# A change to a kernel

A Trainium2 kernel in raw Bass. Each change is traced through the code before it is run; then its result is given, and at the end why.

## The inputs

From the reference program:

~~~python
D_MODEL = 1024
BATCH = 1
SEQ = 256
DEPTH = 1
SSM_WIDTH = D_MODEL
SSM_GROUP = 16
SSM_GROUPS = SSM_WIDTH // SSM_GROUP
SSM_STATE = 64
SSM_CHUNK = 128
DT_MIN = 1e-3
DT_MAX = 1e-1
HEAD_DIM = 64
HEADS_PER_GROUP = D_MODEL // 128
DILATED_GROUPS = ((128, 1), (512, 4), (2048, 16))
N_DIL = len(DILATED_GROUPS)
ATTN_WIDTH = HEADS_PER_GROUP * HEAD_DIM
QKV_WIDTH = N_DIL * ATTN_WIDTH
ROPE_DIM = HEAD_DIM // 4
ROPE_THETA = 500000.0
Q_BLOCK = 128
NEG_INF = -1e30
EPS = 1e-6
SPLITS = (SSM_WIDTH, SSM_WIDTH, QKV_WIDTH, QKV_WIDTH, QKV_WIDTH, ATTN_WIDTH, D_MODEL, D_MODEL)
IN_WIDTH = sum(SPLITS)
HG_HEADS = 4
HG_DK = 128
HG_DV = 128
HG_WIDTH = HG_HEADS * HG_DK
HG_CHUNK = 64
DA_HEADS = 4
DA_HEAD = 64
DA_VDIM = 2 * DA_HEAD
DA_QK_WIDTH = DA_HEADS * 2 * DA_HEAD
DA_WIDTH = DA_HEADS * DA_VDIM
ROPE_THETA_2 = 10000.0
N_GROUPS = 4
EXPERTS_PER_GROUP = 8
N_EXPERTS = N_GROUPS * EXPERTS_PER_GROUP
TOP_K = 2
D_FF_EXPERT = 512
MOE_BLOCK = 128
def setup_inputs(seed=0):
    out = dict(first_inputs(seed))
    for name, value in second_inputs(seed + 1).items():
        if name != "x":
            out[name + "_2"] = value
    return out
def setup_inputs(seed=0):
    import zlib
    import numpy as np
    out = dict(_drawn_inputs(seed))
    spreads = {}
    factors = {'norm_w': 3.113,
     'lam_re': 200.0,
     'lam_im': 2.731,
     'b_re': 2.885,
     'b_im': 4.164,
     'c_im': 2.961,
     'q_norm_w': 3.795,
     'k_norm_w': 4.434,
     'hg_out_norm_2': 28.88,
     'da_k_norm_2': 15.481,
     'da_out_norm_2': 107.351,
     'b_router_group_2': 29.112,
     'b_router_expert_2': 31.856,
     'norm_mix_2': 2.956,
     'da_q_norm_2': 4.734,
     'norm_moe_2': 7.776}
    for name, (base, spread) in spreads.items():
        noise = np.random.default_rng([zlib.crc32(name.encode()), seed]).standard_normal(out[name].shape)
        drawn = base * np.exp(spread * noise) if base else spread * noise
        out[name] = __import__('jax').numpy.asarray(drawn.astype(out[name].dtype))
    for name, factor in factors.items():
        out[name] = (out[name] * factor).astype(out[name].dtype)
    return out
~~~

## The kernel

This version passes the check below. Parts that the changes do not touch are left out, as marked.

~~~python
import math
from contextlib import ExitStack
import numpy as np
import concourse.bass as bass
from concourse import mybir
F32 = mybir.dt.float32
I32 = mybir.dt.int32
ALU = mybir.AluOpType
ACT = mybir.ActivationFunctionType
AX = mybir.AxisListType
P = 128
T = 256
# ... lines 13 to 25 left out
ATT_TOKENS = np.arange(T).reshape(P, 2).T
CONST_AT = {}
# ... lines 28 to 34 left out
def constants():
    c = np.zeros((P, NCONST), np.float32)
# ... lines 37 to 39 left out
    p = np.arange(P)[:, None]
    put("ident", np.eye(P))
    for i in range(2):
        t, s = ATT_TOKENS[i][:, None], ATT_TOKENS.reshape(1, T)
        own = ATT_TOKENS[i][None, :]
        rows = [(s <= t) & (t - s <= 128), (own <= t) & ((t - own) % 4 == 0), (own <= t) & ((t - own) % 16 == 0)]
        put(f"mask{i}", np.concatenate([np.where(r, 0.0, NEG) for r in rows], 1))
    put("none", 0.0)
    put("causal", np.where(np.arange(P)[None, :] <= p, 0.0, NEG))
    put("tri64", (p % 64) <= np.arange(64)[None, :])
    put("slots", np.arange(1, 33) - PLACE0)
    put("upper", (p <= np.arange(P)[None, :]) - PLACE0 * np.eye(P))
    put("iota", np.arange(16)[None, :])
    put("chunk0", (np.arange(256) % 64 != 0)[None, :])
    put("inv_freq", (np.float32(500000.0) ** (-np.arange(0, 16, 2, dtype=np.float32) / np.float32(16)))[None, :])
    inv = np.float32(10000.0) ** (-np.arange(32, dtype=np.float32) / np.float32(32))
    ang = (p + P * np.arange(2)[None, :]).astype(np.float32)[:, :, None] * inv[None, None, :]
    put("cos2", np.cos(ang.astype(np.float32)).reshape(P, 64))
    put("sin2", np.sin(ang.astype(np.float32)).reshape(P, 64))
    put("halfpi", HALF_PI)
    put("eps", EPS)
    put("folds", np.array([-0.25, -0.5, -HALF_PI])[None, :])
    put("ones", 1.0)
    for n in (4, 8):
        put(f"lower{n}", -2.0 ** -126 * np.tri(n, n, -1).reshape(1, n * n))
# ... lines 65 to 97 left out
NSEM_RING = 8
UNIT = 4096
# ... lines 100 to 112 left out
def ssm_layout(inputs):
    par = np.empty((P, 3, 32), np.float32)
    for n, name in enumerate(("lam_re", "lam_im")):
        par[:, n] = inputs[name][0].reshape(32, 2, 64).transpose(1, 2, 0).reshape(P, 32)
    par[:, 2] = np.broadcast_to(inputs["log_dt"][0].reshape(32, 2, 1), (32, 2, 64)).transpose(1, 2, 0).reshape(P, 32)
    bt = np.zeros((2, 4, 2, 16, 8, 2, 64), np.float32)
    ct = np.zeros((2, 2, 64, 8, 4, 2, 16), np.float32)
    for n, part in enumerate(("re", "im")):
        b = inputs["b_" + part][0].reshape(8, 4, 2, 64, 16)
        c = inputs["c_" + part][0].reshape(8, 4, 2, 16, 64)
# ... lines 123 to 125 left out
    return par.reshape(P, 96), bt.reshape(2, P, 1024), ct.reshape(2, P, 1024)
def qk_columns(inputs):
    gains = np.concatenate([inputs["q_norm_w"][0], inputs["k_norm_w"][0]])
    gains = np.concatenate([np.ones((6, 16), np.float32), gains[:, 16:]], 1)
    return np.concatenate([gains, gains], 1).T
def qk_rows(inputs):
    gains = np.concatenate([inputs["q_norm_w"][0], inputs["k_norm_w"][0]])[:, :16]
    return np.broadcast_to(gains.reshape(1, 96), (P, 96))
def column_layout(inputs):
    return np.concatenate([inputs[name][0].reshape(KD, P).T for name in ("norm_w", "d_skip")], 1)
LAID_OUT = ("positions", "q_norm_w", "k_norm_w", "lam_re", "lam_im", "log_dt", "b_re", "b_im", "c_re", "c_im", "norm_w", "d_skip", "norm_mix_2")
FRONT = ([(f"u{n}", "w_in", W1COLS["u"] + 512 * n, 8) for n in range(2)]
# ... lines 138 to 148 left out
IN_UNITS = ("w_in", "w_glu", "w_ssm_out", "w_attn_out", "w_o", "w_in_2", "w_branch_hg_2", "w_branch_da_2", "w_out_2",
            "w1_2", "w3_2", "w2_2")
def front_units(inputs):
    units = np.empty((len(FRONT), P, UNIT), np.float32)
    for n, (_, name, c0, k) in enumerate(FRONT):
        w = inputs[name][0]
        w = w if c0 is None else w[:, c0:c0 + 512]
        if name == "w_in" and c0 < 1024:
            units[n] = w.reshape(k, P, 4, P).transpose(1, 2, 0, 3).reshape(P, UNIT)
        else:
            units[n] = w.reshape(k, P, -1).transpose(1, 0, 2).reshape(P, UNIT)
    return units
def wo_units(inputs):
    return inputs["w_o"][0].reshape(KD, P, 2, 512).transpose(2, 1, 0, 3).reshape(2, P, UNIT)
def expert_units(inputs):
    units = np.empty((8, 12, P, 4, 2, 512), np.float32)
    for m, name in enumerate(("w1_2", "w3_2")):
        w = inputs[name][0].reshape(8, 4, 4, 2, P, 512).transpose(0, 2, 4, 1, 3, 5)
        for half in range(2):
            units[:, 4 * half + 2 * m:4 * half + 2 * m + 2] = w[:, 2 * half:2 * half + 2]
# ... lines 169 to 175 stand in the diff
    with stack:
        def sb(name, shape, dt=F32):
            return stack.enter_context(nc.sbuf_tensor(name, shape, dt))
        def sem(name):
            return stack.enter_context(nc.semaphore(name))
        mem = sb("mem", [P, 6 * UNIT + 22528])
        ring = mem[:, 0:NSEM_RING * UNIT].rearrange("p (s n) -> p s n", s=NSEM_RING)
        area = mem[:, 6 * UNIT:]
        xres = sb("xres", [P, TT, D])
        xn = sb("xn", [P, TT, D])
        hT = sb("hT", [P, KD, T])
        con = sb("con", [P, NCONST])
        small = sb("small", [P, 972])
        psum = stack.enter_context(nc.psum_tensor("psum", [P, 8, 512], F32))
        banks = [psum[:, i, :] for i in range(8)]
        def C(name):
            a, w = CONST_AT[name]
            return con[:, a:a + w]
        ident = C("ident")
        halfpi, eps = C("halfpi"), C("eps")
        quarter_off, half_off, halfpi_off = (C("folds")[:, n:n + 1] for n in range(3))
        def carve(start, sizes):
            got, at = [], start
            for n in sizes:
                got.append(area[:, at:at + n])
                at += n
            assert at <= 22528, at
# ... lines 203 to 205 left out
        order = {u[0]: i for i, u in enumerate(FRONT)}
# ... lines 207 to 210 left out
        def load_unit(sp, n):
# ... lines 212 to 214 left out
            sp.dma_start(ring[:, s, :], A["front"][n]).then_inc(slot_loaded[s], 16)
        def unit_ready(pe, name):
# ... lines 217 to 219 left out
            return ring[:, n % SLOTS_BLOCKS, :].rearrange("p (k n) -> p k n", k=k)
        def project(pe, w, i, dst, lhs, c0=0):
# ... lines 222 to 225 left out
        def project_part(pe, w, i, dst, lhs, ks, c0=0):
            for k in ks:
                ins = pe.matmul(dst, lhs[:, k, P * i:P * i + P], w[:, k, c0:c0 + 512], start=(k == 0), stop=(k == lhs.shape[1] - 1))
            return ins
        def project_att(pe, w, i, dst):
            tokens = hT[:, :, :].rearrange("p k (j r) -> p k r j", r=2)
            for k in range(KD):
                ins = pe.matmul(dst, tokens[:, k, i], w[:, k, :], start=(k == 0), stop=(k == KD - 1))
            return ins
        def project_turned(pe, w, blocks, dst, rhs):
            nk = rhs.shape[1]
            for m in blocks:
                at = T * (m % 2)
                for k in range(nk):
                    ins = pe.matmul(dst[:, at:at + T], w[:, k, P * m:P * m + P], rhs[:, k, :], start=(k == 0), stop=(k == nk - 1))
            return ins
        def project_t(pe, w, m, dst, rhs):
            nk = rhs.shape[1]
            for k in range(nk):
# ... lines 245 to 250 stand in the diff
        FF = 512
        earlier_loads = [len(range(s, n_blocks, SLOTS_BLOCKS)) for s in range(SLOTS_BLOCKS)] + [0] * (NSEM_RING - SLOTS_BLOCKS)
        earlier_loads[4] += 1
        assert 2 * UNITS % NSEM_RING == 0
        AHEAD = UNITS
        IN_RING = {0: 4, 1: 5, 2: 6, 3: 7, 4: 3, 6: 0, 7: 1, 8: 2}
        QUADS = UNITS // 4
        first_loaded = sem("first_loaded")
        PAIR_SLOTS, QUAD_SLOTS = (4, 5, 6, 7, 3, 0), (4, 6, 3)
        pair_loaded, quad_loaded, right_loaded = [slot_loaded[s] for s in PAIR_SLOTS], [slot_loaded[s] for s in QUAD_SLOTS], slot_loaded[1]
        loads_ahead = [n + 1 for n in earlier_loads]
        sixth_sides = [hT[:, :, :].rearrange("p k t -> p (k t)"), area[:, 10240:12288]]
        eleventh, twelfth = area[:, 13312:17408], area[:, 18432:22528]
        sums_ = xn[:, :, :].rearrange("p i n -> p (i n)")
        tenth_parts = [area[:, 12288:13312], con[:, CONST_AT["mask0"][0]:CONST_AT["mask0"][0] + 1024], sums_[:, 0:1024], sums_[:, 1024:2048]]
        sixth_loaded, tenth_loaded, eleventh_loaded, twelfth_loaded = (sem(n) for n in (
            "sixth_loaded", "tenth_loaded", "eleventh_loaded", "twelfth_loaded"))
        def ring_slot(u):
            return u % NSEM_RING
        def load_double(sp, j, group, half):
            s = ring_slot(half * UNITS + 2 * j)
            at = 2 * UNIT * (j % 2)
            sp.dma_start(mem[:, UNIT * s:UNIT * s + 2 * UNIT], A["experts"][group, j // 2, :, at:at + 2 * UNIT]).then_inc(pair_loaded[j], 16)
        def load_quad(sp, j, group, half):
            s = ring_slot(half * UNITS + 4 * j)
            src = A["experts"][bass.ds(group, 1), j].rearrange("g p n -> p (g n)")
            sp.dma_start(mem[:, UNIT * s:UNIT * s + 4 * UNIT], src).then_inc(quad_loaded[j], 16)
        def load_last_two(sp, wait):
            s, last = (ring_slot(UNITS + m) for m in (10, 11))
            src = A["experts"][N_GROUPS - 1, QUADS - 1, :, 2 * UNIT:4 * UNIT]
            wait(10)
# ... lines 282 to 288 stand in the diff
            u = {there: unit for unit, there in IN_RING.items()}[slot]
            sp.dma_start(ring[:, slot, c], ahead_of(u, c)).then_inc(slot_loaded[slot], 16)
        def load_tenth(sp, q):
            sp.dma_start(tenth_parts[q], ahead_of(9, slice(1024 * q, 1024 * q + 1024))).then_inc(tenth_loaded, 16)
        def load_sixth(sp, side):
            sp.dma_start(sixth_sides[side], ahead_of(5, slice(2048 * side, 2048 * side + 2048))).then_inc(sixth_loaded, 16)
        work = mem[:, 4 * UNIT:6 * UNIT]
        phase = work[:, 0:1024].rearrange("p (b n) -> p b n", b=2)
        sin_t = work[:, 1024:2048].rearrange("p (b n) -> p b n", b=2)
        cos_t = work[:, 2048:3072].rearrange("p (b n) -> p b n", b=2)
        tmp_a, tmp_b = work[:, 3584:4096], work[:, 4096:4608]
        rot_re, rot_im = work[:, 4608:5120], work[:, 5120:5632]
        scanned = work[:, 5632:7680].rearrange("p (b a n) -> p b a n", b=2, a=2)
        scan_re, scan_im = scanned[:, :, 0, :], scanned[:, :, 1, :]
        pool_tmp = work[:, 7680:8192]
        uT_, BTr_, BTi_, CTr_, CTi_, fa_, fb_, Hr_, Hi_, ptmp2, qT_, kT_, v_ = carve(
            0, [2048, 1024, 1024, 1024, 1024, 512, 512, 1024, 1024, 512, 3072, 3072, 3072])
        uT = uT_.rearrange("p (j t) -> p j t", j=8)
        BTr, BTi = (b.rearrange("p (j s) -> p j s", j=8) for b in (BTr_, BTi_))
        CTr, CTi = (b.rearrange("p (j s) -> p j s", j=8) for b in (CTr_, CTi_))
# ... lines 309 to 404 left out
        ths_, tha_ = ring[:, 3, 0:2048], ring[:, 3, 2048:4096]
# ... lines 406 to 431 left out
        def first_piece(at, width):
            return A["first"][P * at:P * (at + width)].rearrange("(p n) -> p n", p=P)
        def sync_of_first_layer(sp):
            sp.dma_start(con[:, 0:NCONST1], first_piece(0, NCONST1)).then_inc(con_in, 16)
            for n in range(2):
                sp.dma_start(x_turned[:, 4 * n:4 * n + 4, :], first_piece(NCONST1 + 2048 * n, 1024)).then_inc(xT_in[n], 16)
                sp.dma_start(ring[:, 0, 1024 * n:1024 * n + 1024], first_piece(NCONST1 + 2048 * n + 1024, 1024)).then_inc(u_block_in[n], 16)
            sp.dma_start(ring[:, 0, 2048:4096], first_piece(NCONST1 + 4096, 2048)).then_inc(slot_loaded[0], 16)
            for n, dst in enumerate((BTr_, BTi_)):
# ... lines 441 to 452 left out
            def load(dst, src, **kw):
                sp.dma_start(dst, src, **kw).then_inc(par2_in, 16)
# ... lines 455 to 492 left out
        def scalar_of_first_layer(act):
# ... lines 494 to 508 left out
            def take_u(j):
                pj.to_read(act, PJ_U + j)
                pj.emptied(act.activation(uT[:, j, :], pj.tile(j)[:, 0:256], ACT.Copy), PJ_U + j)
            def folds(pr):
# ... lines 513 to 516 left out
                act.activation(decay[:, b, :, 1:256], bc(mag_c[:, 2 * pr:2 * pr + 2].unsqueeze(2), [P, 2, 255]), ACT.Copy)
# ... lines 518 to 552 left out
            for h in range(STEPS):
# ... lines 554 to 558 left out
                for d in dense_of(h):
# ... lines 560 to 569 left out
                    elif name[:-1] == "v":
# ... lines 571 to 573 left out
                    pj.emptied(act.activation(dst, pj.tile(s)[:, :], ACT.Copy), s)
# ... lines 575 to 584 left out
                    if s is not None and d == dense_of(h)[0]:
# ... lines 586 to 590 left out
                        tq.emptied(act.activation(dst[:, 2 * q:2 * q + 2, :].rearrange("p h t -> p (h t)"), tq.tile(s)[:, :], ACT.Copy,
                                                  scale=qk_col[:, w:w + 1]), s)
            gelu_tanh(1)
            for a in range(ATT_STEPS):
# ... lines 595 to 602 left out
                for w, s in enumerate(att_fills(a)):
                    tp.to_read(act, s)
                    tp.emptied(act.activation(pT[a % 2][:, w], tp.tile(s)[:, :], ACT.Copy), s)
# ... lines 606 to 629 left out
            pj.emptied(act.activation(first_product, pj.tile(PJ_WO)[:, :], ACT.Copy, scale=1.0 / 16), PJ_WO)
            for n, (s, i, c) in enumerate(((2, 0, 0), (4, 1, 1), (5, 0, 1), (6, 1, 0))):
# ... lines 632 to 634 left out
                if n == 2:
                    act.wait_ge(xT2_full, 1)
                    for k in range(4, 8):
                        act.activation(raw2[:, k, :], banks[4 + k // 2][:, 256 * (k % 2):256 * (k % 2) + 256], ACT.Copy,
# ... lines 639 to 642 left out
            act.activation(rows2, banks[2][:, 0:256], ACT.Copy).then_inc(rows2_ready, 1)
        def tensor_of_first_layer(pe):
# ... lines 645 to 652 left out
            def project_u(n, m):
# ... lines 654 to 657 left out
                w = ring[:, n, :].rearrange("p (m k n) -> p m k n", m=4, k=KD)
                s = PJ_U + 4 * n + m
                pj.to_fill(pe, s)
                for k in range(KD):
                    if s == 0:
                        pe.wait_ge(raw_ready, k + 1)
                    elif s == 2:
# ... lines 665 to 667 left out
            def inputs_of_two_pairs(j):
                if j >= 1:
                    pe.wait_ge(bu_free.sem, 2 * j)
                for n, BT in enumerate((BTr, BTi)):
# ... lines 672 to 675 left out
            def outputs_of_two_pairs(j):
# ... lines 677 to 681 left out
                for n, (CT, H) in enumerate(((CTr, Hr), (CTi, Hi))):
# ... lines 683 to 687 left out
            def scores(a):
                if a == 0:
                    pe.wait_ge(bu_free.sem, PAIRS)
                elif a >= 2:
                    pe.wait_ge(s_free.sem, a - 1)
                j, i = heads_and_tile(a)
                for g, at, keys in ((0, 0, slice(0, T)), (1, T, slice(P * i, P * i + P)), (2, T + P, slice(P * i, P * i + P))):
                    for w in range(2):
                        r = slice(64 * w, 64 * w + 64)
                        ins = pe.matmul(banks[4 + 2 * (a % 2) + w][:, at:at + keys.stop - keys.start],
# ... lines 698 to 739 left out
            def turn_p(a):
# ... lines 741 to 743 left out
                for w, s in enumerate(att_fills(a)):
# ... lines 745 to 748 left out
            def weigh_values(a):
# ... lines 750 to 754 left out
                for c, (tile, g) in enumerate(((0, 0), (1, 0), (i, 1), (i, 2))):
# ... lines 756 to 831 left out
        def vector_of_first_layer(dve):
# ... lines 833 to 898 left out
            def rope_angles():
# ... lines 900 to 906 left out
                c2 = float(np.float32(np.round((2 * math.pi - c1) * 2 ** 20) / 2 ** 20))
# ... lines 908 to 920 left out
            def rotate_and_scan(pr):
# ... lines 922 to 942 left out
                for part, (dst, src) in enumerate(((scan_re, rot_re), (scan_im, rot_im))):
                    if part:
                        dve.wait_ge(bu_free.sem, pr + 1)
                    ins = dve.tensor_tensor_scan(out=dst[:, b], data0=decay_[:, 512 * b:512 * b + 512], data1=src, initial=0.0,
# ... lines 947 to 1076 left out
            a11, a12, a21, a22 = (mT[:, k:k + 4, at:at + P] for at in (0, P) for k in (0, 4))
# ... lines 1078 to 1132 left out
        (PJ_HF, PJ_HQ, PJ_DQ, PJ_DK, PJ_HI, PJ_DV, PJ_HOG, PJ_O, PJ_DA, PJ_BHG, PJ_BDA, PJ_WOUT, PJ_END2) = (
            int(n) for n in PJ_END1 + np.cumsum([0, 4, 4, 7, 0, 7, 0, 2, 2, 8, 4, 4, 7]))
        def gate_fill(n):
            return PJ_DA + n
        TP_DK, TP_DQ, TP_KE, TP_ST, TP_DA, TP_DO, TP_R, TP_END2 = (
            int(n) for n in TP_END1 + np.cumsum([0, 2, 2, 2, 1, 10, 2, 4]))
# ... lines 1139 to 1193 left out
        def quarters(eng, left, right):
            return [unit_ready(eng, name)[:, 4 * half:4 * half + 4, :] for name in (left, right) for half in range(2)]
# ... lines 1196 to 1214 left out
        def turned_x(eng, s):
            i, c = QUARTERS_OF_X[s - TP_R]
            dst, src = hT[:, 4 * c:4 * c + 4, P * i:P * i + P], tp.tile(s).rearrange("p (k t) -> p k t", k=4)
            tp.to_read(eng, s)
            if s == TP_R + 3:
                mark(eng.tensor_copy(dst[:, 0:2], src[:, 0:2]), dve3)
                tp.emptied(eng.tensor_copy(dst[:, 2:4], src[:, 2:4]), s)
            else:
                tp.emptied(eng.activation(dst, src, ACT.Copy), s)
        xg_, sel_, selx_, selw_, selT_, th_, act_, hid_, hidT_, y_ = carve(
# ... lines 1225 to 1228 left out
        hidT = hidT_.rearrange("p (k s) -> p k s", k=4)
        misc = area[:, 17408:18376]
        taken = [0]
        def tile3(*shape):
            n = int(np.prod(shape))
# ... lines 1234 to 1236 left out
                ap = ap.rearrange("p (a b) -> p a b", a=shape[0])
            elif len(shape) == 3:
                ap = ap.rearrange("p (a b c) -> p a b c", a=shape[0], b=shape[1])
            return ap
        lg = tile3(2, 36)
        lgg, lge = lg[:, :, 0:4], lg[:, :, 4:36].rearrange("p i (g e) -> p i g e", g=4)
        gmax, gsum, gw = tile3(2), tile3(2), tile3(2)
        gexp, goh, grank = tile3(2, 4), tile3(2, 4), tile3(2, 4)
        gbeaten_, beaten_ = tile3(32), tile3(128)
        gbeaten = gbeaten_.rearrange("p (i e f) -> p i e f", i=2, e=4)
        beaten = beaten_.rearrange("p (i e f) -> p i e f", i=2, e=8)
        prodg_, eg, rank = tile3(64), tile3(2, 8), tile3(2, 8)
        prodg = prodg_.rearrange("p (i g e) -> p i g e", i=2, g=4)
        m1, m2nd, ediff, p1, p2 = (tile3(2) for _ in range(5))
        oh1, oh2, t8, w8 = (tile3(2, 8) for _ in range(4))
        wexp, none_and_chosen, place = tile3(2, 32), tile3(96), tile3(2, 36)
        aexp = none_and_chosen[:, 32:96].rearrange("p (i n) -> p i n", i=2)
        cmax, cnum, warm = tile3(1), tile3(1), tile3(1)
        sweeps = sb("sweeps", [P, 1], I32)
# ... lines 1256 to 1261 stand in the diff
        chosen, places_full, sweeps_ready = sem("chosen"), sem("places_full"), sem("sweeps_ready")
        unit_used = sem("unit_used")
        (sel_ready, selw_ready, gather_full, selT_full, selT_ready, xg_low, xg_high, th_ready, act_ready, hid_ready, hidT_full,
         hidT_ready, y_low, y_high, combined, added, shifted, out_done) = (sem(n) for n in (
             "sel_ready", "selw_ready", "gather_full", "selT_full", "selT_ready", "xg_low", "xg_high", "th_ready", "act_ready",
             "hid_ready", "hidT_full", "hidT_ready", "y_low", "y_high", "combined", "added", "shifted", "out_done"))
        def sweeps_over_groups(eng, group_body, before_sweep=None, after_sweeps=None):
            for half in range(2):
                group_body(half, half, None, half)
            eng.wait_ge(sweeps_ready, 1)
            more = eng.value_load(sweeps[0:1, 0:1], min_val=0, max_val=T // SLOTS - 1)
            with eng.If(more > 0):
                with eng.Fori(0, more) as s:
                    if before_sweep:
                        before_sweep(s)
                    with eng.Fori(0, N_GROUPS - 1, 2) as g:
                        group_body(s * N_GROUPS + g + 2, g, s, 0)
                        group_body(s * N_GROUPS + g + 3, g + 1, s, 1)
                if after_sweeps:
# ... lines 1281 to 1285 left out
            group_body(more * N_GROUPS + N_GROUPS - 1, N_GROUPS - 1, None, 1, last=True)
        def sync_of_experts(sp):
            def free_for(it, m):
                sp.wait_ge(unit_used, it * UNITS + (m - NSEM_RING + 1))
# ... lines 1290 to 1293 left out
            def load_pair(it, g):
                for half in range(2):
                    load_group(it + half, g + half, half)
            for u, loaded in ((0, first_loaded), (1, pair_loaded[0])):
                sp.wait_ge(unit_used, u + 1)
                sp.dma_start(ring[:, ring_slot(UNITS + u), :], A["experts"][1, 0, :, UNIT * u:UNIT * u + UNIT]).then_inc(loaded, 16)
            for j, used in ((1, 4), (2, 8), (3, 9), (4, 14), (5, 16)):
                sp.wait_ge(unit_used, used)
                load_double(sp, j, 1, 1)
            sp.wait_ge(sweeps_ready, 1)
            more = sp.value_load(sweeps[0:1, 0:1], min_val=0, max_val=T // SLOTS - 1)
            with sp.If(more > 0):
                with sp.Fori(0, more) as s:
                    with sp.Fori(0, N_GROUPS - 1, 2) as g:
                        load_pair(s * N_GROUPS + g + 2, g)
            with sp.Fori(2, N_GROUPS - 3, 2) as g:
                load_pair(more * N_GROUPS + g, g)
            load_group(more * N_GROUPS + N_GROUPS - 2, N_GROUPS - 2, 0)
            ending = more * N_GROUPS + N_GROUPS - 1
            load_group(ending, N_GROUPS - 1, 1, QUADS - 1)
# ... lines 1314 to 1323 stand in the diff
            act.activation(gexp, gexp, ACT.Exp)
            act.activation(ediff, ediff, ACT.Exp).then_inc(exp_out3, 1)
            def group(it, g, s, half, last=False):
                act.wait_ge(selT_full, it + 1)
                act.activation(selT_, banks[6][:, 0:256], ACT.Copy).then_inc(selT_ready, 1)
                act.wait_ge(unit_used, it * UNITS + 6)
                act.activation(th_, banks[0], ACT.Tanh, scale=0.5).then_inc(th_ready, 1)
                act.wait_ge(hidT_full, it + 1)
# ... lines 1332 to 1339 stand in the diff
                pe.matmul(banks[6][:, 0:256], ident, con[:, 0:256], start=True, stop=True)
            pe.wait_ge(chosen, 3)
            up, ones = C("upper"), C("ones")
            pe.matmul(banks[5][:, 0:64], up, none_and_chosen[:, 32:96], start=True, stop=False)
            pe.matmul(banks[5][:, 0:64], ones, none_and_chosen[:, 0:64], start=False, stop=True).then_inc(places_full, 1)
            pe.matmul(banks[7][:, 0:32], ones, aexp[:, 0, :], start=True, stop=False)
            pe.matmul(banks[7][:, 0:32], ones, aexp[:, 1, :], start=False, stop=True).then_inc(counts_full, 1)
            def unit_of_pair(it, half, m):
                if isinstance(it, int) and it == 1 and m == 0:
                    pe.wait_ge(first_loaded, 16)
                else:
                    s = PAIR_SLOTS[m // 2] if isinstance(it, int) else QUAD_SLOTS[m // 4]
                    pe.wait_ge(slot_loaded[s], it * 16 + 16 * loads_ahead[s])
                w = ring[:, ring_slot(half * UNITS + m), :].rearrange("p (e n) -> p e n", e=GROUP_OF)
                return [w[:, q] for q in range(GROUP_OF)]
            def unit_of_last_group(it, half, m):
                if m < 10:
                    return unit_of_pair(it, half, m)
# ... lines 1358 to 1364 stand in the diff
                    unit = twelfth
                elif not last:
# ... lines 1367 to 1375 stand in the diff
                    sides = [side.rearrange("p (e n) -> p e n", e=2) for side in sixth_sides]
                    return [sides[q // 2][:, q % 2] for q in range(GROUP_OF)]
                if u == 9:
                    pe.wait_ge(tenth_loaded, 64)
                    return tenth_parts
                if u == 10:
                    pe.wait_ge(eleventh_loaded, 16)
                    w = eleventh.rearrange("p (e n) -> p e n", e=GROUP_OF)
                else:
                    s = IN_RING[u]
                    pe.wait_ge(slot_loaded[s], 16 * loads_ahead[s])
                    w = ring[:, s, :].rearrange("p (e n) -> p e n", e=GROUP_OF)
                return [w[:, q] for q in range(GROUP_OF)]
            def group(it, g, s, half, last=False):
                first = isinstance(it, int)
                expert_unit = unit_of_first_group if first and it == 0 else unit_of_last_group if last else unit_of_pair
                if s is not None:
                    pe.wait_ge(shifted, s + 4)
                pe.wait_ge(sel_ready, it + 1)
                soon = first and it == 0
                def gather(ks):
                    for k in ks:
                        bank = banks[2 if soon and k < 2 else 4 + k // 4]
                        for i in range(2):
                            ins = pe.matmul(bank[:, P * (k % 4):P * (k % 4) + P], xres[:, i, P * k:P * k + P],
# ... lines 1401 to 1405 left out
                for m in range(8):
# ... lines 1407 to 1410 left out
                        gather(range(4, KD))
                    if m == 4:
                        pe.wait_ge(xg_high, it + 1)
                    w = expert_unit(it, half, m)
                    for kk in range(2):
                        k = 4 * (m // 4) + 2 * (m % 2) + kk
                        for q in range(GROUP_OF):
                            ins = pe.matmul(banks[m // 2 % 2][32 * q:32 * q + 32, :], xgT[:, k, 32 * q:32 * q + 32],
                                            w[q][:, FF * kk:FF * kk + FF], start=(k == 0), stop=(k == KD - 1), tile_position=(0, 32 * q))
                    ins.then_inc(unit_used, 1)
                    if m == 5:
                        if not soon:
                            pe.wait_ge(added, it * len(ADDITIONS))
                        pe.wait_ge(selw_ready, it + 1)
                        for i in range(2):
                            ins = pe.transpose(banks[6][:, P * i:P * i + P], selw_[:, P * i:P * i + P], ident)
                        ins.then_inc(selT_full, 1)
                pe.wait_ge(hid_ready, it + 1)
                for k in range(4):
                    ins = pe.transpose(banks[7][:, P * k:P * k + P], hid_[:, P * k:P * k + P], ident)
# ... lines 1431 to 1438 stand in the diff
                        k = 2 * (m % 2) + kk
                        for q in range(GROUP_OF):
                            r = slice(32 * q, 32 * q + 32)
                            if m < 10:
# ... lines 1443 to 1467 stand in the diff
                    if n < 4:
                        pe.wait_ge(added, it * len(ADDITIONS) + n - 1)
                    add_up(n)
            sweeps_over_groups(pe, group, after_sweeps=lambda: pe.wait_ge(restored, 2))
        def vector_of_experts(dve):
            dve.wait_ge(var3_done, 1)
            step = lambda ins: link(dve, ins, dve3)
            step(dve.reciprocal(rstd3, rstd3))
            dve.memset(none_and_chosen[:, 0:32], 0.0).then_inc(chosen, 1)
            dve.memset(place[:, :, EXPERTS:EXPERTS + GROUP_OF], 0.0).then_inc(shifted, 1)
            b2 = lambda ap, n: bc(ap.unsqueeze(2), [P, 2, n])
            for i in range(2):
                dve.wait_ge(logits_full, i + 1)
                step(dve.scalar_tensor_tensor(out=lg[:, i], in0=banks[4 + i][:, 0:36], scalar=rstd3[:, i:i + 1], in1=biasr,
                                              op0=ALU.mult, op1=ALU.add))
            def ranks(out, x, n, lower, beats):
                other, own = bc(x.unsqueeze(2), [P, 2, n, n]), bc(x.unsqueeze(3), [P, 2, n, n])
                step(dve.tensor_tensor(beats, other, own, ALU.subtract))
                least = bc(lower.rearrange("p (e f) -> p e f", e=n).unsqueeze(1), [P, 2, n, n])
                step(dve.tensor_tensor(beats, beats, least, ALU.is_gt))
# ... lines 1488 to 1510 left out
            def take(k, n, bank, signal):
                dve.tensor_tensor(xgT[:, k:k + n, :], bank[:, P * (k % 4):P * (k % 4 + n)].rearrange("p (k s) -> p k s", k=n),
# ... lines 1513 to 1516 left out
            select(slice(0, GROUP_OF), counted).then_inc(sel_formed, 1)
# ... lines 1518 to 1541 left out
            step(dve.tensor_scalar(cnum, cmax, 1.0 / SLOTS, (SLOTS - 1) / SLOTS - (SLOTS - 1) / (2 * SLOTS) - 1.0, ALU.mult, ALU.add))
            step(dve.tensor_scalar(cnum, cnum, ROUND, ROUND, ALU.add, ALU.subtract))
            dve.tensor_copy(sweeps[:, :], cnum).then_inc(sweeps_ready, 1)
            def group(it, g, s, half, last=False):
                four = bass.ds(g * GROUP_OF, GROUP_OF)
                dve.wait_ge(sel_ready, it + 1)
                if s is not None:
                    dve.wait_ge(shifted, s + 4)
                dve.tensor_tensor(selw, sel, bc(wexp[:, :, four].unsqueeze(3), [P, 2, 4, SLOTS]), ALU.mult).then_inc(selw_ready, 1)
                if not (isinstance(it, int) and it == 0):
                    take_gathered(it, 0, xg_low)
                take_gathered(it, 1, xg_high)
                dve.wait_ge(selw_ready, it + 1)
                select(bass.ds((g + 1) * GROUP_OF, GROUP_OF)).then_inc(sel_formed, 1)
                dve.wait_ge(sel_formed, it + 2)
                scale_selection().then_inc(sel_ready, 1)
                dve.wait_ge(th_ready, it + 1)
                dve.scalar_tensor_tensor(out=act_, in0=th_, scalar=1.0, in1=banks[0], op0=ALU.add, op1=ALU.mult).then_inc(act_ready, 1)
                dve.wait_ge(act_ready, it + 1)
                dve.wait_ge(unit_used, it * UNITS + 8)
# ... lines 1562 to 1571 stand in the diff
                step(dve.tensor_scalar(place[:, :, 0:EXPERTS], place[:, :, 0:EXPERTS], float(SLOTS), None, ALU.subtract))
                select(slice(0, GROUP_OF)).then_inc(moved, 1)
                dve.wait_ge(moved, s + 1)
                scale_selection().then_inc(shifted, 1)
            def first_places():
                step(dve.tensor_copy(place[:, :, 0:EXPERTS], first_place))
                select(slice(2 * GROUP_OF, 3 * GROUP_OF)).then_inc(restored, 1)
                dve.wait_ge(restored, 1)
                scale_selection().then_inc(restored, 1)
                dve.wait_ge(restored, 2)
            sweeps_over_groups(dve, group, next_places, first_places)
        scope = ExitStack()
        block = scope.enter_context(nc.Block())
        @block.sync
        def _(sp):
            sync_of_first_layer(sp)
            sp.wait_ge(m_done, 4)
            load_ahead(sp, 3)
            load_tenth(sp, 1)
            sp.wait_ge(lam_in, 1)
            def load_router(dst, src, **kw):
                sp.dma_start(dst, src, **kw).then_inc(router_in, 16)
# ... lines 1594 to 1600 left out
            sp.dma_start(twelfth, ahead_of(UNITS - 1)).then_inc(twelfth_loaded, 16)
            for n in range(n_units1 + SLOTS_BLOCKS, n_blocks):
# ... lines 1603 to 1608 left out
                elif FRONT[n][0] == "gda1":
# ... lines 1610 to 1613 left out
                elif FRONT[n][0] == "bda":
                    sp.wait_ge(ds_full, 8)
                    load_ahead(sp, 4, slice(2048, 4096))
                elif FRONT[n][0] == "wout1":
# ... lines 1618 to 1624 left out
            sp.dma_start(eleventh, ahead_of(UNITS - 2)).then_inc(eleventh_loaded, 16)
# ... lines 1626 to 1637 left out
        def _(act):
# ... lines 1639 to 1642 left out
            for h in range(4):
                pj.to_read(act, PJ_HQ + h)
                pj.emptied(act.activation(hq_t[:, h, :], pj.tile(PJ_HQ + h)[:, 0:256], ACT.Copy), PJ_HQ + h)
            act.wait_ge(f_ready, 1)
            act.activation(b_, f_, ACT.Ln).then_inc(ln_ready, 1)
            def evacuate(dst, s):
                pj.to_read(act, s)
                pj.emptied(act.activation(dst, pj.tile(s)[:, :], ACT.Copy), s)
# ... lines 1651 to 1661 left out
            def evacuate_turned(dst, first, n, scale=1.0):
                for s in range(first, first + n):
                    tp.to_read(act, s)
                    at = 512 * (s - first)
                    tp.emptied(act.activation(dst[:, at:at + 512], tp.tile(s)[:, :], ACT.Copy, scale=scale), s)
# ... lines 1667 to 1676 left out
            for a, h, q, nk in da_pieces():
# ... lines 1678 to 1697 left out
                act.activation(daT_sb[a % 2][:, 0:nk], tp.tile(da_turned(a))[:, 0:nk], ACT.Copy).then_inc(daT_ready, 1)
# ... lines 1699 to 1701 left out
            for n, last in enumerate((2, 4, 5, 6)):
                i, c = QUARTERS_OF_X[n]
                pj.after_read(act, PJ_WOUT + last)
# ... lines 1705 to 1718 left out
        def _(pe):
# ... lines 1720 to 1730 left out
            for m in range(4):
                s = PJ_HF + m
                pj.to_fill(pe, s)
                for n, k in enumerate((4, 5, 6, 7, 0, 1, 2, 3)):
# ... lines 1735 to 1748 left out
            def project_all(names, first, lhs):
                for n, name in enumerate(names):
# ... lines 1751 to 1790 left out
            for i in range(2):
                for h, c in ((h, 2 * i + odd) for h in range(4) for odd in range(2)):
                    half = slice(64 * (c % 2), 64 * (c % 2) + 64)
                    at = 64 * (2 * h + c // 2)
                    ins = pe.matmul(tp.tile(TP_ST)[half, at:at + 64], krel[:, h, 64 * c:64 * c + 64], qrel[:, h, 64 * c:64 * c + 64],
# ... lines 1796 to 1822 left out
            def da_scores(a, h, q, nk):
                if a == 0:
                    pe.wait_ge(state_done.sem, 3)
                elif a >= 2:
# ... lines 1827 to 1925 left out
        def _(dve):
            vector_of_first_layer(dve)
            dve.wait_ge(rows2_ready, 1)
            for h in range(4):
                pj.to_read(dve, PJ_HF + h)
                pj.emptied(dve.tensor_tensor(hf_raw[:, h, :], pj.tile(PJ_HF + h)[:, 0:256], rows2, ALU.mult), PJ_HF + h)
                if h == 1:
                    dve.wait_ge(hT2_ready, 1)
                    a11, a12, a21, a22 = (hT[:, k:k + 4, at:at + P] for at in (0, P) for k in (0, 4))
# ... lines 1935 to 2021 left out
            for dst, src in ((e3_, k_), (e2_, k_), (e1_, hq_), (e4_, hq_)):
                link(dve, dve.tensor_tensor(dst, dst, src, ALU.mult), prod_ready)
# ... lines 2024 to 2111 left out
            a11, a12, a21, a22 = (m2T[:, k:k + 4, at:at + P] for at in (0, P) for k in (0, 4))
# ... lines 2113 to 2115 left out
            for n in range(4):
# ... lines 2117 to 2130 left out
                elif n == 2:
# ... lines 2132 to 2137 left out
            def add_product(n, x, scale, last=True):
                pj.to_read(dve, PJ_WOUT + n)
                ins = dve.scalar_tensor_tensor(out=x, in0=pj.tile(PJ_WOUT + n)[:, :], scalar=scale, in1=x, op0=ALU.mult, op1=ALU.add)
                if last:
                    pj.emptied(ins, PJ_WOUT + n)
                    pj.after_read(dve, PJ_WOUT + n)
            add_product(0, x12, -0.5, last=False)
            add_product(0, x22, -0.5, last=False)
# ... lines 2146 to 2159 left out
def kernel(**inputs):
# ... lines 2161 to 2164 left out
    source = {name: np.asarray(inputs[name]) for name in INPUTS}
    laid_out = {name: a for name, a in source.items() if name not in LAID_OUT and name not in IN_UNITS}
    xT = source["x"][0].reshape(T, 2, KD // 2, P).transpose(1, 3, 2, 0)
# ... lines 2168 to 2172 left out
    for name, a in laid_out.items():
        a = np.ascontiguousarray(a)
# ... lines 2175 to 2178 left out
    for name, a in (("qk_rows", qk_rows(source)), ("qk_columns", qk_columns(source)), ("columns", column_layout(source)), ("ssm_par", par), ("norm_mix", source["norm_mix_2"][0].reshape(KD, P).T)):
        at, width = CONST_AT[name]
        first[:, at:at + width] = a
    pieces = [first[:, 0:NCONST1]] + [a for n in range(2) for a in (xT[n], u_first[:, 1024 * n:1024 * n + 1024])] + [u_first[:, 2048:4096]]
    arrays["in_first"] = np.concatenate([np.ascontiguousarray(a, dtype=np.float32).reshape(-1) for a in pieces])
    aps["first"] = nc.dram_tensor("in_first", arrays["in_first"].shape, F32, kind="ExternalInput").ap()
# ... lines 2185 to 2190 left out
~~~

## The check

Each version is built for the chip and then run in the instruction-level simulator with its race detector on. The run must end, and the outputs must be finite and agree with the reference within bounds. A version can fail by a data race, a semaphore race, a deadlock, NaN or inf, wrong values, a read of memory that it has not written, or a refusal by the build. The simulator fills memory that was never written with NaN and refuses most reads of bytes that still belong to an earlier tile. The race detector takes semaphore waits and drains, with what follows from them, as order. Queue order serves between TensorE's matmuls and transposes, except in the row-tile case below; on another engine it does not order a compute instruction's write after an earlier compute instruction's read, whatever the distance. It also counts as data races, when nothing orders them, two engines on one PSUM bank and 32-partition quadrant, reads included; two matmuls from different row tiles of one tiling mode into one bank and quadrant; and two Pool instructions in which different Q7 cores both read or both write the same 16 partitions, the cores being counted from each operand's start partition. A wait on an engine's compute instruction covers its earlier compute instructions. Most reads of SBUF or PSUM bytes last written under another tensor's name are refused, padding included.

## Change 1, to the kernel above

~~~diff
--- before.py
+++ after.py
@@ -169,7 +169,8 @@
     w = inputs["w2_2"][0].reshape(8, 4, 2, 2, P, 2, 512)
     units[:, 8:12] = w.transpose(0, 5, 2, 4, 1, 3, 6).reshape(8, 4, P, 4, 2, 512)
     last = units[:, 11].reshape(8, P, 4, 2, 2, 256).transpose(0, 1, 4, 2, 3, 5)
-    units[:, 11] = last.reshape(8, P, 4, 2, 512)
+    right = last[:, :, 1].reshape(8, P, 4, 2, 2, 128).transpose(0, 1, 4, 2, 3, 5)
+    units[:, 11] = np.stack([last[:, :, 0].reshape(8, P, 2048), right.reshape(8, P, 2048)], 2).reshape(8, P, 4, 2, 512)
     return units.reshape(8, 3, 4, P, UNIT).transpose(0, 1, 3, 2, 4).reshape(8, 3, P, 4 * UNIT)
 def build(nc, A, out):
     stack = ExitStack()
@@ -245,6 +246,7 @@
                 ins = pe.matmul(dst, w[:, k, P * m:P * m + P], rhs[:, k, :], start=(k == 0), stop=(k == nk - 1))
             return ins
         ADDITIONS = [(0, 0, 512), (1, 0, 512), (0, 512, 256), (1, 512, 256), (0, 768, 256), (1, 768, 256)]
+        LAST_ADDITIONS = ADDITIONS[0:4] + [(0, 768, 128), (1, 768, 128), (0, 896, 128), (1, 896, 128)]
         left_loaded, left_full, restored = sem("left_loaded"), sem("left_full"), sem("restored")
         EXPERTS, GROUP_OF, SLOTS = 32, 4, 32
         N_GROUPS, UNITS = EXPERTS // GROUP_OF, 12
@@ -282,7 +284,8 @@
             sp.dma_start(ring[:, s, :], src[:, 0:UNIT]).then_inc(first_loaded, 16)
             wait(11)
             sp.dma_start(ring[:, last, 0:2048], src[:, UNIT:UNIT + 2048]).then_inc(left_loaded, 16)
-            sp.dma_start(ring[:, last, 2048:4096], src[:, UNIT + 2048:2 * UNIT]).then_inc(right_loaded, 16)
+            for c, loaded in ((2048, right_loaded), (3072, twelfth_loaded)):
+                sp.dma_start(ring[:, last, c:c + 1024], src[:, UNIT + c:UNIT + c + 1024]).then_inc(loaded, 16)
         def ahead_of(u, c=slice(0, UNIT)):
             return A["experts"][0, u // 4, :, UNIT * (u % 4) + c.start:UNIT * (u % 4) + c.stop]
         def load_ahead(sp, slot, c=slice(0, UNIT)):
@@ -1256,6 +1259,8 @@
         first_place = tile3(2, 32)
         def total(n):
             return banks[6 + n] if n < 2 else banks[4 + n][:, 0:256] if n < 4 else banks[n - 2][:, 0:256]
+        def last_total(n):
+            return total(n) if n < 4 else banks[2 + n % 2][:, 128 * (n // 2 - 2):128 * (n // 2 - 2) + 128]
         counts_full = sem("counts_full")
         dve3, sel_formed, moved = Signal(sem("dve_step3")), sem("sel_formed"), sem("moved")
         exp_in3, exp_out3 = sem("exp_in3"), sem("exp_out3")
@@ -1314,10 +1319,10 @@
             free_for(ending, 9)
             load_double(sp, 4, N_GROUPS - 1, 1)
             load_last_two(sp, lambda m: free_for(ending, m))
-            for m, (i, at, width) in enumerate(ADDITIONS):
+            for m, (i, at, width) in enumerate(LAST_ADDITIONS):
                 sp.wait_ge(added, (more * N_GROUPS + N_GROUPS - 1) * len(ADDITIONS) + m + 1)
                 sp.dma_start(out[0, P * i:P * i + P, at:at + width], xn[:, i, at:at + width]).then_inc(out_done, 16)
-            sp.wait_ge(out_done, 16 * len(ADDITIONS))
+            sp.wait_ge(out_done, 16 * len(LAST_ADDITIONS))
         def scalar_of_experts(act):
             act.activation(warm, eps, ACT.Exp)
             act.wait_ge(exp_in3, 2)
@@ -1332,8 +1337,14 @@
                 act.activation(hidT_, banks[7], ACT.Copy, scale=0.5).then_inc(hidT_ready, 1)
                 act.wait_ge(left_full, it + 1)
                 act.activation(y_[:, 512:768], banks[3][:, 0:256], ACT.Copy).then_inc(y_high, 1)
-                act.wait_ge(unit_used, it * UNITS + 12)
-                act.activation(y_[:, 768:1024], banks[1][:, 0:256], ACT.Copy).then_inc(y_high, 1)
+                if last:
+                    act.wait_ge(left_full, it + 2)
+                    act.activation(y_[:, 768:896], banks[1][:, 0:128], ACT.Copy).then_inc(y_high, 1)
+                    act.wait_ge(unit_used, it * UNITS + 12)
+                    act.activation(y_[:, 896:1024], banks[0][:, 0:128], ACT.Copy).then_inc(y_high, 1)
+                else:
+                    act.wait_ge(unit_used, it * UNITS + 12)
+                    act.activation(y_[:, 768:1024], banks[1][:, 0:256], ACT.Copy).then_inc(y_high, 1)
             sweeps_over_groups(act, group)
         def tensor_of_experts(pe):
             for n in range(6):
@@ -1358,7 +1369,7 @@
                 pe.wait_ge(first_loaded, 32)
                 w = ring[:, ring_slot(half * UNITS + m), :].rearrange("p (e n) -> p e n", e=GROUP_OF)
                 return [w[:, q] for q in range(GROUP_OF)]
-            def half_of_last(it, half, side, last):
+            def half_of_last(it, half, side, last, quarter=0):
                 unit = ring[:, ring_slot(half * UNITS + UNITS - 1), :]
                 if isinstance(it, int) and it == 0:
                     pe.wait_ge(twelfth_loaded, 16)
@@ -1367,9 +1378,13 @@
                     unit_of_pair(it, half, UNITS - 1)
                 elif side == 0:
                     pe.wait_ge(left_loaded, 16)
+                elif quarter == 0:
+                    pe.wait_ge(right_loaded, 16 + 16 * loads_ahead[1])
                 else:
-                    pe.wait_ge(right_loaded, 16 + 16 * loads_ahead[1])
-                return unit[:, 2048 * side:2048 * side + 2048].rearrange("p (e n) -> p e n", e=GROUP_OF)
+                    pe.wait_ge(twelfth_loaded, 32)
+                if side == 0:
+                    return unit[:, 0:2048].rearrange("p (e k n) -> p e k n", e=GROUP_OF, k=2)
+                return unit[:, 2048:4096].rearrange("p (c e k n) -> p e k c n", c=2, e=GROUP_OF, k=2)
             def unit_of_first_group(it, half, u):
                 if u == 5:
                     pe.wait_ge(sixth_loaded, 32)
@@ -1431,8 +1446,8 @@
                 ins.then_inc(hidT_full, 1)
                 pe.wait_ge(hidT_ready, it + 1)
                 def add_up(n):
-                    i, at, width = ADDITIONS[n]
-                    pe.matmul(total(n), selT_[:, P * i:P * i + P], y_[:, at:at + width], start=True, stop=True).then_inc(combined, 1)
+                    i, at, width = (LAST_ADDITIONS if last else ADDITIONS)[n]
+                    pe.matmul((last_total if last else total)(n), selT_[:, P * i:P * i + P], y_[:, at:at + width], start=True, stop=True).then_inc(combined, 1)
                 for m in range(8, 11):
                     w = expert_unit(it, half, m)
                     for kk in range(2):
@@ -1443,25 +1458,37 @@
                                 ins = pe.matmul(banks[2][r, :], hidT[:, k, r], w[q][:, 512 * kk:512 * kk + 512],
                                                 start=(k == 0), stop=(k == 3), tile_position=(0, 32 * q))
                             else:
-                                for side, bank in enumerate((3, 1)):
-                                    c = 512 * kk + 256 * side
-                                    ins = pe.matmul(banks[bank][r, 0:256], hidT[:, k, r], w[q][:, c:c + 256],
+                                for bank, at, n in ((3, 0, 256), (1, 256, 128), (0, 384, 128)) if last else ((3, 0, 256), (1, 256, 256)):
+                                    c = 512 * kk + at
+                                    ins = pe.matmul(banks[bank][r, 0:n], hidT[:, k, r], w[q][:, c:c + n],
                                                     start=(k == 0), stop=False, tile_position=(0, 32 * q))
                     ins.then_inc(unit_used, 1)
                     if m == 9:
                         pe.wait_ge(selT_ready, it + 1)
                         pe.wait_ge(y_low, it + 1)
                         add_up(0)
-                for side, bank in enumerate((3, 1)):
-                    if side:
-                        add_up(1)
-                    w = half_of_last(it, half, side, last)
+                def last_products(sums, w):
                     for kk in range(2):
                         for q in range(GROUP_OF):
                             r = slice(32 * q, 32 * q + 32)
-                            ins = pe.matmul(banks[bank][r, 0:256], hidT[:, 2 + kk, r], w[:, q, 256 * kk:256 * kk + 256],
+                            ins = pe.matmul(sums[r], hidT[:, 2 + kk, r], w[:, q, kk],
                                             start=False, stop=(kk == 1), tile_position=(0, 32 * q))
-                    ins.then_inc(*((unit_used, 1) if side else (left_full, 1)))
+                    return ins
+                last_products(banks[3][:, 0:256], half_of_last(it, half, 0, last)).then_inc(left_full, 1)
+                add_up(1)
+                if last:
+                    pe.wait_ge(y_high, it * 2 + 1)
+                    for n in (2, 3):
+                        pe.wait_ge(added, it * len(ADDITIONS) + n - 1)
+                        add_up(n)
+                    for c in range(2):
+                        w = half_of_last(it, half, 1, last, c)[:, :, :, c]
+                        last_products(banks[1 - c][:, 0:128], w).then_inc(unit_used if c else left_full, 1)
+                        pe.wait_ge(y_high, it * 2 + 2 + c)
+                        for n in (4 + 2 * c, 5 + 2 * c):
+                            add_up(n)
+                    return
+                last_products(banks[1][:, 0:256].rearrange("p (c n) -> p c n", c=2), half_of_last(it, half, 1, last)).then_inc(unit_used, 1)
                 for n in range(2, 6):
                     if n % 2 == 0:
                         pe.wait_ge(y_high, it * 2 + n // 2)
@@ -1562,10 +1589,10 @@
                 dve.tensor_tensor(hid_, act_, banks[1], ALU.mult).then_inc(hid_ready, 1)
                 dve.wait_ge(unit_used, it * UNITS + 10)
                 dve.tensor_copy(y_[:, 0:512], banks[2]).then_inc(y_low, 1)
-                for n, (i, at, width) in enumerate(ADDITIONS):
+                for n, (i, at, width) in enumerate(LAST_ADDITIONS if last else ADDITIONS):
                     dst, x = xn[:, i, at:at + width], xres[:, i, at:at + width]
                     dve.wait_ge(combined, it * len(ADDITIONS) + (n + 1))
-                    dve.tensor_tensor(dst, x if isinstance(it, int) and it == 0 else dst, total(n), ALU.add).then_inc(added, 1)
+                    dve.tensor_tensor(dst, x if isinstance(it, int) and it == 0 else dst, (last_total if last else total)(n), ALU.add).then_inc(added, 1)
                 if not last:
                     dve.wait_ge(added, it * len(ADDITIONS) + len(ADDITIONS))
             def next_places(s):
~~~

### Trace

1. Hunks in order.
- Host `expert_units`: unit 11's right half is re-laid from (e, kk, 256) to (c, e, kk, 128).
- `LAST_ADDITIONS`: eight entries; the last four are 128 columns wide.
- `load_last_two`: the right half becomes two 1024-column DMAs, one on `right_loaded`, one on `twelfth_loaded`.
- `last_total(n)`: for n >= 4, 128-column pieces of banks 2 and 3.
- Sync: eight output DMAs, final wait 16*8.
- ACT: in the last group, two 128-column copies from banks 1 and 0, three `y_high` increments in all.
- `half_of_last`: a `quarter` argument and new views.
- `add_up`: selects the list and the target by `last`.
- Unit 10's products: banks 3, 1 and 0 in the last group.
- `last_products` and the last group's own tail, which returns early.
- DVE: the additions loop over eight entries in the last group.

2. Does the host layout match the device view? `last` is (8, P, side, e, kk, 256). `right` splits 256 into (c, 128) and transposes to (c, e, kk, 128), 2048 values. `np.stack(..., 2)` restores left then right. The view `"p (c e k n) -> p e k c n"` has 2*4*2*128 = 2048, the same order. With `[:, :, :, c]` it is (p, e, k, n), and `w[:, q, kk]` is 128 wide against `banks[1 - c][:, 0:128]`. Outside the last group `w[:, q, kk]` is (p, 2, 128) and the output view is also (p, 2, 128), in true column order. The left view gives 256 columns. This closes.

3. Do the split loads land before use? `right_loaded` still receives one increment of 16 in this function, so the wait `16 + 16 * loads_ahead[1]` keeps its value, for columns 2048:3072. The other piece, 3072:4096, raises `twelfth_loaded`. It had 16 from the `twelfth` load ahead, for which PE waits 16 in group 0. The new DMA follows `wait(11)`, a `unit_used` wait in the last group, long after group 0's unit 11. So 32 can only mean both loads are complete, and the earlier wait for 16 cannot be met by the later one. Closed by `pe.wait_ge(twelfth_loaded, 32)`.

4. Is bank 0 free when unit 10 writes it? In the first eight units bank `m // 2 % 2` is 0 for m = 0, 1, 4, 5. Its readers are ACT's `th_` and DVE's `act_`. DVE waits on `act_ready` before forming `hid_`, which raises `hid_ready`, and PE waits `hid_ready, it + 1` before the hid transposes. Unit 10 comes later. Bank 1's reader is the `hid_` instruction itself. Both banks are free.
Accumulation: m = 10 gives k = 0, 1, with `start=(k == 0)` in each of banks 3, 1, 0 per quadrant q. `last_products` adds k = 2, 3 with `start=False`. There is one group per bank and quadrant, so no start clears another's bits. Bank 0's 128 columns start at k = 0 too.

5. Do the ACT waits and counts agree? Let it be the last index, L. `left_full` has L + 1 after the left half and L + 2 after `c = 0`, since `unit_used if c else left_full` takes `left_full` first. ACT waits L + 1, copies bank 3 (`y_high` = 2L + 1), waits L + 2, copies bank 1 (2L + 2), waits `unit_used` 12L + 12, copies bank 0 (2L + 3). Products at c = 0 target `banks[1]`, at c = 1 `banks[0]`, matching. PE waits 2L + 1, then 2L + 2 and 2L + 3. No cycle: each ACT copy depends on a product issued before the matching PE wait. During c = 1's products PE writes bank 0 and ACT reads bank 1 no longer, having been waited for.
In `sync`, outputs wait on `added` 6L + 1 to 6L + 8; DVE makes eight. Final wait 128 matches eight DMAs.

6. Which banks do the totals use? `total(0)` is bank 6, `total(1)` bank 7, `total(2)` = `banks[4 + 2]` = bank 6, `total(3)` bank 7. `last_total(4)` is `banks[2][:, 0:128]`, `last_total(5)` is `banks[3][:, 0:128]`, `last_total(6)` is `banks[2][:, 128:256]`, `last_total(7)` is `banks[3][:, 128:256]`.
First uses: bank 2 was copied by DVE into `y_[:, 0:512]`, waited for through `y_low`; bank 3 was read by ACT, waited for through `y_high` 2L + 1. So n = 4 and n = 5 are safe writes.

7. Are reused banks freed by their DVE readers? For n = 2 and 3 the code has `pe.wait_ge(added, it * len(ADDITIONS) + n - 1)`, that is 6L + 1 and 6L + 2: DVE's reads of banks 6 and 7 for n = 0 and 1 are finished. For n = 6, PE writes bank 2 again after `add_up(4)` wrote it and DVE is to read it. What stands between?
- PE: `add_up(4)`, `add_up(5)`, c = 1's loaded wait, eight matmuls into bank 0, `pe.wait_ge(y_high, 2L + 3)`, then `add_up(6)` into bank 2.
- DVE: `wait_ge(combined, 6L + 5)`, then the addition reading `banks[2][:, 0:128]`, then `added` 6L + 5.

8. Could the order follow from another engine? `y_high` 2L + 3 comes from ACT, which waited on `unit_used` 12L + 12, raised by PE. ACT waits on nothing from DVE there. `twelfth_loaded` 32 comes from a DMA that sync issued after a `unit_used` wait, before its first wait on an `added` of this group. The last `added` value PE has waited for is 6L + 2. So nothing makes DVE's read for n = 4 precede `add_up(6)`. The same holds for n = 5 against `add_up(7)` in bank 3.

9. Do disjoint columns excuse it? The read is columns 0:128 and the write 128:256, on all 128 partitions, hence the same bank and all four quadrants. The Trainium skill's PSUM page says a TensorE write and a VectorE read of one bank and quadrant collide even at disjoint columns, and asks for guarding by bank and quadrant rather than by address. The stated check counts such a pair as a data race. In time, eight matmuls and an ACT copy separate the two, but that spacing is not a semaphore order.

10. Remaining places: DVE's writes of `xn` in the last group use the columns the output DMA then reads after `added`, ordered. `y_[:, 768:896]` and `y_[:, 896:1024]` are written before the `add_up` that reads them, via `y_high`. The operands are PE to PSUM, ACT and DVE from PSUM; all legal.

11. Weighing: loads, layout, counts and accumulation close. The one fault left is bank reuse at n = 6 and 7 without a wait on `added`; it lacks order on every schedule and is met in the last group. The forecast is a PSUM bank conflict reported as a data race, between `add_up(6)` on bank 2 and DVE's addition for n = 4.

Verdict before the run: it fails with a data race (chance of passing: 7 in 100).

### Result

The version failed with a data race.

~~~text
PsumBankConflict: PSUM bank conflict (core 0): PE WRITE(psum) and the earlier DVE READ(psum) both use PSUM bank 2, partitions 0-31, and nothing orders them: the earlier instruction is DVE instruction #760 and engine PE is only synchronized with DVE instructions through #757.
Prior Instruction I-7041 : DVE TensorTensor wait:S[combined]>=R[DVE_tmp_7038] out=[dt.float32@xn_set+768:[[2048, 128], [1, 128]]] in=[dt.float32@xn_set+768:[[2048, 128], [1, 128]], dt.float32@psum_set+1024:[[4096, 128], [1, 128]]] op=AluOpType.add  update:S[added]++1
Current Instruction I-5087 :  PE Matmult wait:S[y_high]>=R[PE_tmp_5084] out=[dt.float32@psum_set+1152:[[4096, 128], [1, 128]]] in=[dt.float32@mem_set+37760:[[47104, 128], [1, 128]], dt.float32@mem_set+34560:[[47104, 128], [1, 128]]] start_tensor_calc=True stop_tensor_calc=True tile_size=(128, 128) tile_position=(0, 0)  update:S[combined]++1
~~~

## Trying a fix

Steps 7 and 8 found it. PE's write at psum_set+1152 is `add_up(6)`; DVE #760, reading psum_set+1024 into xn_set+768, is the n = 4 addition. DVE #757 is n = 1, PE's last `added` wait. `add_up(7)` in bank 3 has the same gap after n = 5.

~~~diff
--- before.py
+++ after.py
@@ -1487,4 +1487,6 @@
                         pe.wait_ge(y_high, it * 2 + 2 + c)
                         for n in (4 + 2 * c, 5 + 2 * c):
+                            if c:
+                                pe.wait_ge(added, it * len(ADDITIONS) + n - 1)
                             add_up(n)
                     return
~~~

For n = 6 and 7 the waits ask for 6L + 5 and 6L + 6, which DVE raises after reading banks 2 and 3 for n = 4 and 5. Those additions need only `combined` 6L + 5 and 6L + 6, already issued by `add_up(4)` and `add_up(5)`, so no cycle forms. No count changes. What remains is a second fault hidden behind the first, in the new layout or a left-out line; the trace's checks of loads and banks make that unlikely. Chance of passing: 90 in 100.

The patched version passed the check.

The run confirms that the two waits on `added` order the reuse of banks 2 and 3; the patched version was not run on a chip. This cures the fault, with order only for n = 6 and 7, where it is needed, and keeps the split into eight additions. With it, `add_up(6)` can no longer overlap DVE's addition for n = 4, nor `add_up(7)` the one for n = 5. The bank choice in `last_total` is another place to mend.

## Why change 1 failed

The rule is on the Trainium skill's PSUM page: a TensorE write and a VectorE read of one bank and quadrant collide even at disjoint columns. By that page, an overlap on trn2 raises `PSUM_COLLISION` and the read mostly returns wrong data; whether the two would overlap in time here was not measured.

Before the change, totals 4 and 5 filled banks 2 and 3 once per group, and the reused banks 6 and 7 were guarded by `pe.wait_ge(added, ...)`.

The trace in hindsight. Steps 7 and 8 decided it, and the first run bore them out. It also bears out step 9: other columns of the same bank do not excuse the pair.

The bank 3 pair, n = 5 against n = 7, is not in the message; it is read from the code alone.

To carry over. When a change puts a further PSUM result into a bank, check that its write is ordered, by a wait or by what follows from one, against every other engine's access to the same bank and 32-partition quadrant; other columns of the bank do not help.
